# A change to a kernel

A Trainium2 kernel in Tile. Each change is traced through the code before it is run; then its result is given, and at the end why.

## The inputs

From the reference program:

~~~python
D_MODEL = 1024
BATCH = 1
SEQ = 256
DEPTH = 2
GRID_W = 64
CTX_LEN = 256
HEAD_DIM = 64
Q_BLOCK = 128
D_FF = 2816
N_MOD = 9
ROPE_BASE = 10000.0
EPS = 1e-6
NEG = -1e30
A_HEADS = 8
A_KV_HEADS = 2
A_WINDOW = 128
B_HEADS = 4
B_V_DIM = 2 * HEAD_DIM
C_HEADS = 8
C_Q_RANK = 768
C_KV_RANK = 256
C_NOPE = 64
C_ROPE = 32
C_V = 64
D_HEADS = 8
D_WIN_ROWS = 8
D_WIN_COLS = 16
N_EVEN = (DEPTH + 1) // 2
N_ODD = DEPTH // 2
AB_SPLITS = (A_HEADS * HEAD_DIM, B_HEADS * 2 * HEAD_DIM, A_KV_HEADS * HEAD_DIM, A_KV_HEADS * HEAD_DIM, B_HEADS * 2 * HEAD_DIM, B_HEADS * B_V_DIM)
AB_Q_WIDTH = AB_SPLITS[0] + AB_SPLITS[1]
AB_IN = sum(AB_SPLITS)
AB_OUT = A_HEADS * HEAD_DIM + B_HEADS * B_V_DIM
CD_SPLITS = (C_Q_RANK, D_HEADS * HEAD_DIM, C_KV_RANK + C_ROPE, D_HEADS * HEAD_DIM, D_HEADS * HEAD_DIM)
CD_Q_WIDTH = CD_SPLITS[0] + CD_SPLITS[1]
CD_IN = sum(CD_SPLITS)
CD_OUT = C_HEADS * C_V + D_HEADS * HEAD_DIM
NORM_EPS = 1e-6
D_FF_2 = 2752
A_HEADS_2 = 6
A_WIDTH = 384
def setup_inputs(seed=0):
    out = dict(first_inputs(seed))
    for name, value in second_inputs(seed + 1).items():
        if name != "x":
            out[name + "_2"] = value
    return out
def setup_inputs(seed=0):
    import zlib
    import numpy as np
    out = dict(_drawn_inputs(seed))
    spreads = {}
    factors = {'a_q_norm': 8.0,
     'a_k_norm': 8.0,
     'a_sink': 8.0,
     'b_q_norm': 4.565,
     'b_k_norm': 4.424,
     'b_lambda_q1': 6.615,
     'b_lambda_k1': 8.0,
     'b_lambda_q2': 5.075,
     'b_lambda_k2': 7.941,
     'c_q_a_norm': 8.0,
     'c_kv_a_norm': 5.801,
     'c_q_nope_norm': 8.0,
     'c_q_rope_norm': 8.0,
     'c_k_nope_norm': 8.0,
     'c_k_rope_norm': 8.0,
     'd_q_norm': 8.0,
     'd_k_norm': 8.0,
     'd_rpb': 3.79,
     'ffn1_norm_2': 2.958,
     'rwkv_k_k_2': 7.21,
     'rwkv_k_a_2': 4.365,
     'rwkv_ln_w_2': 5.464,
     'rwkv_ln_b_2': 8.0,
     'rwkv_vres_mu_2': 11.185,
     'rwkv_v0_2': 16.687,
     'dsa_kv_norm_2': 6.484,
     'ffn2_norm_2': 4.386,
     'final_norm_2': 7.886}
    for name, (base, spread) in spreads.items():
        noise = np.random.default_rng([zlib.crc32(name.encode()), seed]).standard_normal(out[name].shape)
        drawn = base * np.exp(spread * noise) if base else spread * noise
        out[name] = jnp.asarray(drawn.astype(out[name].dtype))
    for name, factor in factors.items():
        out[name] = (out[name] * factor).astype(out[name].dtype)
    return out
~~~

## The kernel

This version passes the check below. Parts that the changes do not touch are left out, as marked.

~~~python
import math
from contextlib import ExitStack
import numpy as np
import concourse.bass as bass
import concourse.tile as tile
from concourse import mybir
from concourse._compat import with_exitstack
from concourse.masks import make_identity
F32 = mybir.dt.float32
F32R = mybir.dt.float32r
I32 = mybir.dt.int32
AF = mybir.ActivationFunctionType
OP = mybir.AluOpType
AX = mybir.AxisListType
PSUM = bass.MemoryType.PSUM
P = 128
D = 1024
KT = D // P
S = 256
T2 = 2 * S
NF = 22
NH = NF // 2
CH = 2048
EPS = 1e-6
NEG = -1e30
ROW_SPEC = [("a_q_norm", 64), ("a_k_norm", 64), ("b_q_norm", 64), ("b_k_norm", 64), ("b_lambda_q1", 64),
# ... lines 27 to 29 left out
COL_SPEC = [("b_sub_norm", 1), ("c_q_a_norm", 6), ("c_kv_a_norm", 2), ("final_norm", 8), ("v0", 3)]
# ... lines 31 to 33 left out
CON_SPEC = [("bones", P), ("far", P), ("swap", P), ("lt", 64), ("le", 64), ("eye", 64), ("lvl", 6 * 64),
            ("rcos", S), ("rsin", S),
            ("dec", 4 * S)]
CON_A = 3 * P + 9 * 64
FAR = -3e38
TAKEN = -3.3e38
N_SLOT = 18
LANES = {"gi": 8, "gx": 4}
N_RKV = 9
BANKS = {"mm": 3, "pj": 2, "pr": 1, "ax": 2}
TURN = ("mm", "pj", "mm", "pr", "mm", "pj")
def offsets(spec):
    o, n = {}, 0
    for name, w in spec:
        o[name] = (n, n + w)
        n += w
    return o, n
ROW, ROW_N = {}, []
# ... lines 52 to 55 left out
COL, COL_N = offsets(COL_SPEC)
CON, CON_N = offsets(CON_SPEC)
LAM0 = 0.8 - 0.6 * math.exp(-0.3 * 0)
class Net:
    def __init__(s, ctx, tc, a):
        s.tc, s.nc, s.a, s.ctx = tc, tc.nc, a, ctx
        nc = s.nc
        s.cst = ctx.enter_context(tc.tile_pool(name="cst", bufs=1))
        s.ps = ctx.enter_context(tc.tile_pool(name="ps", bufs=1, space=PSUM))
        s.ident = s.cst.tile([P, P], F32, name="ident")
        make_identity(nc, s.ident)
        s.ones = s.cst.tile([P, P], F32, name="ones")
# ... lines 68 to 70 left out
        s.sqa, s.rs, s.rcs = [None, None], [None, None], [None, None]
        s.epst = s.cst.tile([P, 1], F32, name="epst")
        nc.vector.memset(s.epst, EPS)
        s.epsg = s.cst.tile([P, 1], F32, name="epsg")
        nc.vector.memset(s.epsg, 64e-5)
        s.colt = s.cst.tile([P, COL_N], F32, name="colt")
        nc.sync.dma_start(s.colt, a["colc"])
        s.colh = s.cst.tile([P, COL_N], F32, name="colh")
        nc.vector.tensor_scalar(s.colh, s.colt, 0.5, None, op0=OP.mult)
    def block(s, ctx, name, n_raw, n_spl):
        s.wraw = ctx.enter_context(s.tc.tile_pool(name=name + "raw", bufs=n_raw))
        s.wspl = ctx.enter_context(s.tc.tile_pool(name=name + "spl", bufs=n_spl))
        s.nrm = ctx.enter_context(s.tc.tile_pool(name=name + "nrm", bufs=1))
        s.small = ctx.enter_context(s.tc.tile_pool(name=name + "small", bufs=4))
        s.hp = ctx.enter_context(s.tc.tile_pool(name=name, bufs=1))
    def bank(s, tag, n):
        return s.ps.tile([P, 512], F32, name=tag, tag=tag, bufs=BANKS[tag])[:, :n]
    def mm(s, n=512):
        s.turn = (s.turn + 1) % len(TURN)
        return s.bank(TURN[s.turn], n)
    def ax(s, n=512):
        return s.bank("ax", n)
    def raw(s, src, n):
        t = s.wraw.tile([P, CH], F32, name="wr", tag="wr")
        s.nc.sync.dma_start(t[:, :n], src)
        return t
    def chunk(s, src, n=CH, unit=P):
        t = s.raw(src, n)
        size = -(-n // unit // 4) * unit
        parts = []
        for a in range(0, n, size):
            m = min(size, n - a)
            h = s.wspl.tile([P, CH // 4], F32R, name="wh", tag="wh")
            l = s.wspl.tile([P, CH // 4], F32R, name="wl", tag="wl")
            s.split(h[:, :m], l[:, :m], t[:, a:a + m])
            parts.append((h, l))
        def w(a, m=P):
            i, a = a // size, a % size
            return tuple(v[:, a:a + m] for v in parts[i])
        return w
    def split(s, h, l, x):
        s.nc.scalar.activation(h, x, AF.Copy)
        s.nc.vector.tensor_tensor(l, x, h.bitcast(F32), OP.subtract)
    def mm3(s, out, l, r, start, stop):
        nc = s.nc
        (lh, ll), (rh, rl) = l, r
        nc.tensor.matmul(out, lh, rh, start=start, stop=False)
        nc.tensor.matmul(out, lh, rl, start=False, stop=False)
        nc.tensor.matmul(out, ll, rh, start=False, stop=stop)
    def sq_add(s, dt, u):
        nc = s.nc
        x = s.x[u][:, dt]
        if dt == 0:
            s.sqa[u] = (s.hp if u else s.cst).tile([P, S], F32, name=f"sqa{u}", tag=f"sqa{u}", bufs=1)
            nc.scalar.activation(s.sqa[u], x, AF.Square)
        else:
            t = s.nrm.tile([P, S], F32, name="sqt", tag="h1", bufs=3)
            nc.scalar.activation(t, x, AF.Square)
            nc.vector.tensor_tensor(s.sqa[u], s.sqa[u], t, OP.add)
        if dt == KT - 1:
            s.rs[u] = s.cst.tile([P, S], F32, name=f"rs{u}", tag=f"rs{u}", bufs=1)
            s.rcs[u] = s.cst.tile([P, 4], F32, name=f"rc{u}", tag=f"rc{u}", bufs=1)
            nc.scalar.activation(s.rs[u], s.rstd(s.sqa[u], D, out=s.rcs[u]), AF.Copy)
    def token_rstd(s, acc, n, heads=1, eps=EPS, out=None, tag=None, floor=None):
# ... lines 135 to 140 left out
        r = s.small.tile([P, 8], F32, name="rc", tag=f"rc{tag}")[:, :2 * m] if out is None else out
# ... lines 142 to 148 left out
    def rsqrt(s, r, v, tag):
        V = s.nc.vector
        n = v.shape[-1]
        i = s.small.tile([P, 8], I32, name="ri", tag=f"ri{tag}")[:, :n]
        a = s.small.tile([P, 8], F32, name="ra", tag=f"ra{tag}")[:, :n]
        V.tensor_scalar(i, v.bitcast(I32), 1, None, op0=OP.logical_shift_right)
        V.tensor_scalar(r.bitcast(I32), i, -1.0, float(0x5f3759df), op0=OP.mult, op1=OP.add)
        for _ in range(3):
            V.tensor_tensor(a, r, r, OP.mult)
            V.scalar_tensor_tensor(a, a, -0.5, v, op0=OP.mult, op1=OP.mult)
            V.scalar_tensor_tensor(r, a, 1.5, r, op0=OP.add, op1=OP.mult)
        return r
    def rstd(s, acc, n, heads=1, tag=None, **kw):
        nc = s.nc
        r = s.token_rstd(acc, n, heads, tag=tag, **kw)
        T = acc.shape[-1]
        q = s.bank(tag, T) if tag else s.ax(T)
        w = P // heads
        for t in range(T // P):
            for h in range(heads):
                nc.tensor.matmul(q[h * w:(h + 1) * w, t * P:(t + 1) * P],
                                 r[:, 2 * t + h:2 * t + h + 1].to_broadcast([P, w]), s.ident,
                                 start=True, stop=True, tile_position=(0, h * w))
        return q
    def mod_setup(s):
        nc = s.nc
        s.cv = s.hp.tile([P, KT, 2], F32, name="cv")
        nc.sync.dma_start(s.cv, s.a["cT"])
        nc.scalar.activation(s.cv, s.cv, AF.Silu)
        s.bmod = s.hp.tile([P, 2, 72], F32, name="bmod")
        nc.sync.dma_start(s.bmod, s.a["bmodT"])
        s.mod = [s.hp.tile([P, 72, 2], F32, name=f"mod{l}") for l in range(2)]
    def mods(s, l, i):
        nc = s.nc
        pick = s.mp.tile([P, 2, 32], F32, name="pick", tag="pick")
# ... lines 184 to 186 left out
        acc = [s.mp.tile([P, D], F32, name=f"macc{u}", tag=f"macc{u}") for u in range(2)]
        for k0 in range(0, KT, 2):
            w = s.mp.tile([P, CH], F32, name="wm", tag="wm", bufs=2).rearrange("p (k c) -> p k c", k=2)
# ... lines 190 to 207 left out
        m = s.nrm.tile([P, 512], F32, name="mrow", tag="t1", bufs=2)[:, :S]
# ... lines 209 to 222 left out
    def tick(s):
        while s.side:
            try:
                next(s.side[0])
                return
            except StopIteration:
                s.side.pop(0)
    def drain(s):
        while s.side:
            s.tick()
    def mcol(s, l, i, dt, u):
        return s.mod[l][:, 8 * i + dt, u:u + 1]
    def mod_h(s, l, i, units):
        nc = s.nc
        hh = s.hp.tile([P, KT, T2], F32R, name="hh", tag="hh")
        hl = s.hp.tile([P, KT, T2], F32R, name="hl", tag="hl")
        for u in range(units):
            for dt in range(KT):
                s.h_block(l, i, dt, u, hh, hl)
        return hh, hl
    def h_block(s, l, i, dt, u, hh, hl):
        nc = s.nc
        c = slice(u * S, (u + 1) * S)
        t = s.nrm.tile([P, S], F32, name="ht", tag="h1", bufs=3)
        x, sc, sh = s.x[u][:, dt], s.mcol(l, i + 1, dt, u), s.mcol(l, i, dt, u)
        if dt % 2:
            nc.vector.tensor_tensor(t, x, s.rs[u], OP.mult)
            nc.scalar.activation(t, t, AF.Identity, bias=sh, scale=sc)
            nc.scalar.activation(hh[:, dt, c], t, AF.Copy)
            nc.gpsimd.tensor_tensor(hl[:, dt, c], t, hh[:, dt, c].bitcast(F32), OP.subtract)
        else:
            nc.vector.scalar_tensor_tensor(t, x, sc, s.rs[u], op0=OP.mult, op1=OP.mult)
            nc.scalar.activation(hh[:, dt, c], t, AF.Identity, bias=sh)
            nc.vector.scalar_tensor_tensor(hl[:, dt, c], t, sh, hh[:, dt, c].bitcast(F32), op0=OP.add,
                                           op1=OP.subtract)
    def start(s):
        nc = s.nc
        c32 = s.mp.tile([P, KT, 32], F32, name="c32")
        nc.gpsimd.memset(c32, 0.0)
        nc.gpsimd.tensor_copy(c32[:, :, 0:2], s.cv)
        hh = s.hp.tile([P, KT, T2], F32R, name="hh", tag="hh")
        hl = s.hp.tile([P, KT, T2], F32R, name="hl", tag="hl")
        gus = [(s.mm(), s.mm()), (s.mm(), s.mm()), (s.mm(), s.mm())]
        todo = []
        for i in range(0, KT, 2):
            wm = []
            for v in range(2):
                w = (s.mp.tile([P, CH], F32, name="wm", tag="wm", bufs=2) if v else
                     s.wraw.tile([P, CH], F32, name="wr", tag="wr")).rearrange("p (k c) -> p k c", k=KT)
                c = v * D + i * P
                nc.sync.dma_start(w, s.a["w_mod"][0, :, c:c + 2 * P].rearrange("(k p) c -> p k c", p=P))
                wm.append(w)
            wr = s.wraw.tile([P, CH], F32, name="wr", tag="wr")[:, :1536].rearrange("p (j m c) -> p j m c", j=3, m=2)
            for j in range(3):
                nc.sync.dma_start(wr[:, j], s.a["f_gu"][0, j].rearrange("p (m c) -> p m c", m=2)[:, :, i * P:(i + 2) * P])
            p = s.ax(P)
            for k in range(KT):
                for j in range(4):
                    nc.tensor.matmul(p[32 * j:32 * j + 32], c32[:, k], wm[j // 2][:, k, j % 2 * P:j % 2 * P + P],
                                     start=(k == 0), stop=(k == KT - 1), tile_position=(0, 32 * j))
            m = s.nrm.tile([P, 512], F32, name="mrow", tag="t1", bufs=2)[:, :P]
            nc.scalar.activation(m, p, AF.Copy)
            q = s.ax(P)
            nc.tensor.transpose(q, m, s.ident)
            q = q.rearrange("p (v b m) -> p v b m", v=2, b=2)[:, :, :, 0:2]
            for v in range(2):
                dt = slice(8 * v + i, 8 * v + i + 2)
                nc.vector.scalar_tensor_tensor(s.mod[0][:, dt], q[:, v], float(v),
                                               s.bmod[:, 0, dt, None].to_broadcast([P, 2, 2]), op0=OP.add, op1=OP.add)
            for dt in (i, i + 1):
                for u in range(2):
                    s.h_block(0, 0, dt, u, hh, hl)
            todo.append((i, wr))
            if i:
                s.start_gu(gus, hh, hl, *todo.pop(0))
        s.start_gu(gus, hh, hl, *todo.pop(0))
        return hh, hl, gus
    def start_gu(s, gus, hh, hl, i, wr):
        for j in range(3):
            h, l = (s.wspl.tile([P, CH // 4], F32R, name=n, tag=n) for n in ("wh", "wl"))
            s.split(h, l, wr[:, j])
            for m in range(2):
                for k in range(2):
                    c = slice((2 * m + k) * P, (2 * m + k + 1) * P)
                    s.mm3(gus[j][m], (h[:, c], l[:, c]), (hh[:, i + k], hl[:, i + k]), i + k == 0, i + k == KT - 1)
    def ffn(s, gu, dn, hh, hl, units, upd, r=None, first=()):
        nc, tc = s.nc, s.tc
        T = units * S
        cols = [slice(0, T)]
        halves = [slice(u * S, (u + 1) * S) for u in range(units)]
        with tc.tile_pool(name="act", bufs=1) as ap:
            for half in range(2):
                acts = []
                for j in range(NH):
                    if half == 0 and j < len(first):
                        g, u = first[j]
                    else:
                        w = s.chunk(gu[half * NH + j])
                        g, u = s.mm(T), s.mm(T)
                        for c in (halves if half + j == 0 else cols):
                            for m, o in ((0, g), (1, u)):
                                for k in range(KT):
                                    s.mm3(o[:, c], w((m * KT + k) * P), (hh[:, k, c], hl[:, k, c]),
                                          k == 0, k == KT - 1)
                    sg = ap.tile([P, T], F32, name="sg", tag="sg", bufs=2)
                    a = ap.tile([P, T], F32, name="av", tag="av", bufs=2)
                    if r is None:
                        nc.scalar.activation(sg, g, AF.Silu)
                        nc.vector.tensor_tensor(a, u, sg, OP.mult)
                    else:
                        nc.vector.tensor_tensor(a, g, r, OP.mult)
                        nc.scalar.activation(sg, a, AF.Silu)
                        t = ap.tile([P, T], F32, name="tv", tag="tv", bufs=2)
                        nc.vector.tensor_tensor(t, u, r, OP.mult)
                        nc.vector.tensor_tensor(a, t, sg, OP.mult)
                    ah = ap.tile([P, T], F32R, name="ah", tag="ah", bufs=NH + 1)
                    al = ap.tile([P, T], F32R, name="al", tag="al", bufs=NH + 1)
                    s.split(ah, al, a)
                    acts.append((ah, al))
                    s.tick()
                split = half == 1 and units == 2
                for d0 in range(0, KT, 2):
                    ws = [s.chunk(dn[half, d0 + i], NH * P) for i in range(2)]
                    ps = [s.mm(T) for i in range(2)]
                    for c, i in ([(c, i) for c in halves for i in range(2)] if split and d0 == KT - 2
                                 else [(cols[0], i) for i in range(2)]):
                        for j, (ah, al) in enumerate(acts):
                            s.mm3(ps[i][:, c], ws[i](j * P), (ah[:, c], al[:, c]), j == 0, j == NH - 1)
                        for u in range(units):
                            if c.start <= u * S < c.stop:
                                upd(d0 + i, u, ps[i][:, u * S:(u + 1) * S], half == 1)
                    s.tick()
                    s.tick()
    def upd1(s, l, i):
        def f(dt, u, p, last):
            x = s.x[u][:, dt]
            s.nc.vector.scalar_tensor_tensor(x, p, s.mcol(l, i, dt, u), x, op0=OP.mult, op1=OP.add)
            if last:
                s.sq_add(dt, u)
        return f
    def row(s, name):
        return s.rowt[:, slice(*ROW[name])]
    def sigmoid(s, out, x, bias=0.0):
        s.nc.scalar.activation(out, x, AF.Tanh, bias=bias, scale=0.5)
        s.nc.vector.tensor_scalar(out, out, 0.5, 0.5, op0=OP.mult, op1=OP.add)
    def colhalf(s, name, i=0):
        o = COL[name][0] + i
        return s.colh[:, o:o + 1]
    def col(s, name, i=0):
        o = COL[name][0] + i
        return s.colt[:, o:o + 1]
    def head_norm(s, y, nh, d, gain, rope, t, w, out=None, bufs=2):
        nc = s.nc
        n = nh * d
        out = y.rearrange("p (h d) -> p h d", d=d) if out is None else out
        sq = w.tile([P, 512], F32, name="sq", tag="sq", bufs=bufs)[:, :n]
        nc.scalar.activation(sq, y, AF.Square)
        ss = s.small.tile([P, 16], F32, name="ss", tag="ss")[:, :nh]
        nc.vector.tensor_reduce(ss, sq.rearrange("p (h d) -> p h d", d=d), AX.X, OP.add)
        nc.scalar.activation(ss, ss, AF.Sqrt, bias=s.epst, scale=1.0 / d)
        nc.vector.reciprocal(ss, ss)
        y3 = y.rearrange("p (h d) -> p h d", d=d)
        nc.vector.tensor_tensor(y3, y3, ss[:, :, None].to_broadcast([P, nh, d]), OP.mult)
        if rope is None:
            nc.vector.tensor_tensor(out, y3, gain[:, None, :].to_broadcast([P, nh, d]), OP.mult)
            return y
        c, sn = rope
        o = w.tile([P, s.rw], F32, name="ro", tag="ro", bufs=bufs)[:, :n]
        r = w.tile([P, s.rw], F32, name="rr", tag="rr", bufs=bufs)[:, :n]
# ... lines 392 to 402 left out
    def rope_tables(s, tab, gain, d, name):
        nc = s.nc
        f = d // 4
        c = s.atc.tile([P, 2, d], F32, name=name + "c", tag=name + "c")
        sn = s.atc.tile([P, 2, d], F32, name=name + "s", tag=name + "s")
# ... lines 408 to 414 left out
        return c, sn
    def blocks_T(s, y, nb, tag="ax"):
        p = s.bank(tag, 512)
        for b in range(nb):
            s.nc.tensor.transpose(p[:, b * P:(b + 1) * P], y[:, b * P:(b + 1) * P], s.ident)
        return p[:, :nb * P].rearrange("p (b t) -> p b t", b=nb)
    def put_k(s, ke, ko, p, t):
        c = slice(t * P, (t + 1) * P)
        s.nc.scalar.activation(ke[0:64, :, c], p[0:64], AF.Copy)
        s.nc.vector.tensor_copy(ko[64:128, :, c], p[64:128])
    def zeroed(s, pool, nb, n, name):
        ke = pool.tile([P, nb, n], F32, name=name + "e", tag=name + "e")
        ko = pool.tile([P, nb, n], F32, name=name + "o", tag=name + "o")
        s.nc.gpsimd.memset(ke[64:128], 0.0)
        s.nc.gpsimd.memset(ko[0:64], 0.0)
        return ke, ko
    def in_proj(s, wd, groups, hh, hl, post, w):
        nc = s.nc
        at = 0
        for name, n, tiles in groups:
# ... lines 435 to 446 left out
    def out_proj(s, wd, yh, yl, units, upd):
        T = units * S
        halves = [slice(u * S, (u + 1) * S) for u in range(units)]
        for c in range(4):
            w = s.chunk(wd[c], CH, 256)
            ps = [s.mm(T) for j in range(2)]
            for t, j in ([(t, j) for t in halves for j in range(2)] if c == 3 else [(slice(0, T), j) for j in range(2)]):
                for k in range(KT):
                    s.mm3(ps[j][:, t], w(k * 256 + j * P), (yh[k][:, t], yl[k][:, t]), k == 0, k == KT - 1)
                for u in range(units):
                    if t.start <= u * S < t.stop:
                        upd(2 * c + j, u, ps[j][:, u * S:(u + 1) * S], True)
    def exps(s, w, ss, nm, scale=1.0):
        den = s.small.tile([P, 2], F32, name="den", tag="den")
        out = []
        for e, sc in enumerate(ss):
            n = sc.shape[-1]
            p = w.tile([P, 512], F32, name="pe", tag="pe", bufs=4)[:, :n]
            s.nc.scalar.activation(p, sc, AF.Exp, bias=nm[:, e:e + 1], scale=scale, accum_out=den[:, e:e + 1])
            out.append(p)
        return out, den
    def p_T(s, p, pt, t, eng):
        nk = p.shape[-1] // P
        b = s.blocks_T(p, nk)
        c = slice(t * P, (t + 1) * P)
        if eng == 0:
            s.nc.scalar.activation(pt[:, :nk, c], b, AF.Copy)
        else:
            s.nc.vector.tensor_copy(pt[:, :nk, c], b)
    def mix0(s, hh, hl, upd):
        nc, tc = s.nc, s.tc
        s.rw = 512
        with ExitStack() as cx:
            s.atc = cx.enter_context(tc.tile_pool(name="atc", bufs=1))
            k = s.atc
            s.rowt = k.tile([P, ROW_N[0]], F32, name="rowt")
            nc.sync.dma_start(s.rowt, s.a["row0"])
            tab = k.tile([P, 2, 2, 64], F32, name="ropeh")
            nc.sync.dma_start(tab, s.a["rope_head"])
            msk = k.tile([P, 2, P], F32, name="wmask")
            nc.sync.dma_start(msk, s.a["win_mask"])
            gq = k.tile([P, 2, 64], F32, name="gq")
# ... lines 489 to 494 left out
            nsink = k.tile([P, 8], F32, name="nsink")
            nc.vector.tensor_scalar(nsink, s.row("a_sink"), -1.0, None, op0=OP.mult)
            lam = k.tile([P, 2], F32, name="lam")
            for i in range(2):
                t = k.tile([P, 64], F32, name=f"lt{i}")
# ... lines 500 to 502 left out
            nlam = k.tile([P, 1], F32, name="nlam")
            nc.vector.tensor_tensor(nlam, lam[:, 1:2], lam[:, 0:1], OP.subtract)
            nc.vector.tensor_scalar(nlam, nlam, -LAM0, None, op0=OP.add)
            gsub = k.tile([P, 1], F32, name="gsub")
            nc.vector.tensor_scalar(gsub, s.col("b_sub_norm"), 1.0 - LAM0, None, op0=OP.mult)
            qA = k.tile([P, 4, T2], F32, name="qA", tag="qA")
            qB = k.tile([P, 4, T2], F32, name="qB")
            kAe, kAo = s.zeroed(k, 1, T2, "kA")
            kBe, kBo = s.zeroed(k, 4, T2, "kB")
            vA = k.tile([P, 4, P], F32, name="vA")
            vB = k.tile([P, 4, 512], F32, name="vB")
            with tc.tile_pool(name="inp", bufs=1) as w:
                def post(name, t, p):
# ... lines 516 to 520 left out
                    y = w.tile([P, 512], F32, name="yr", tag="yr", bufs=3)[:, :n]
# ... lines 522 to 539 left out
            yh = s.hp.tile([P, KT, T2], F32R, name="yh", tag="hh")
            yl = s.hp.tile([P, KT, T2], F32R, name="yl", tag="hl")
            with tc.tile_pool(name="att", bufs=1) as w:
                for j in range(4):
                    for seg in range(2):
# ... lines 545 to 547 left out
                        pts = [w.tile([P, 4, S], F32, name=f"ptt{e}", tag=f"ptt{e}", bufs=2) for e in range(2)]
                        for t in range(2):
                            q = qA[:, j, seg * S + t * P:seg * S + (t + 1) * P]
                            sc, nm = [], s.small.tile([P, 2], F32, name="nm", tag="nm")
# ... lines 552 to 561 left out
                            es = s.small.tile([P, 2], F32, name="es", tag="es")
# ... lines 563 to 577 left out
                yb = k.tile([P, 4, T2], F32, name="yb", tag="qA")
                for h in range(4):
                    for seg in range(2):
                        nk = 4 if seg == 0 else 2
                        k0 = 4 - nk
                        pt = w.tile([P, 4, S], F32, name="ptt0", tag="ptt0", bufs=2)
                        for t in range(2):
                            q = qB[:, h, seg * S + t * P:seg * S + (t + 1) * P]
                            sc, nm = [], s.small.tile([P, 2], F32, name="nm", tag="nm")
# ... lines 587 to 602 left out
                for h in range(4):
                    sq = s.nrm.tile([P, T2], F32, name="ysq", tag="t1", bufs=2)
# ... lines 605 to 609 left out
    def mix1(s, hh, hl, upd):
        nc, tc = s.nc, s.tc
        s.rw = 256
        with ExitStack() as cx:
            s.atc = cx.enter_context(tc.tile_pool(name="atd", bufs=1))
            k = s.atc
            s.rowt = k.tile([P, ROW_N[1]], F32, name="rowt")
            nc.sync.dma_start(s.rowt, s.a["row1"])
            tab = k.tile([P, 2, 2, 32], F32, name="ropem")
# ... lines 619 to 621 left out
            gd = k.tile([P, 64], F32, name="gd")
            nc.vector.tensor_scalar(gd, s.row("d_q_norm"), 0.125, None, op0=OP.mult)
            qC = k.tile([P, 8, S], F32, name="qC")
            kC = k.tile([P, 8, T2], F32, name="kC")
            vC = k.tile([P, 4, 512], F32, name="vC")
            qDe, qDo = s.zeroed(k, 4, S, "qD")
            kD = k.tile([P, 4, T2], F32, name="kD")
            vD = k.tile([P, 4, 512], F32, name="vD")
            krt = k.tile([P, 4, 32], F32, name="krt")
            def latent(w, c0, nb, T, gain):
                lh = w.tile([P, nb, T], F32R, name="lh")
                ll = w.tile([P, nb, T], F32R, name="ll")
                acc = s.nrm.tile([P, T], F32, name="lacc", tag="t1", bufs=2)
                for b in range(nb):
# ... lines 636 to 645 left out
                    else:
                        t = s.nrm.tile([P, T], F32, name="lsq", tag="t1", bufs=2)
                        nc.scalar.activation(t, p, AF.Square)
                        nc.vector.tensor_tensor(acc, acc, t, OP.add)
                rc = w.tile([P, 2 * T // P], F32, name="rc")
                return lh, ll, s.token_rstd(acc, nb * P, out=rc)
            def put96(src, dst, t):
                c = slice(t * P, (t + 1) * P)
                for g in range(2):
                    p = s.ax()
                    for h in range(4):
                        nc.tensor.transpose(p[:96, h * P:(h + 1) * P], src[:, 4 * g + h, :], s.ident)
                    nc.scalar.activation(dst[:96, 4 * g:4 * g + 4, c],
                                         p[:96].rearrange("p (h t) -> p h t", h=4), AF.Copy)
            def raw_y(w, p, bufs=2, scale=1.0):
                y = w.tile([P, 512], F32, name="yr", tag="yr", bufs=bufs)[:, :p.shape[-1]]
                nc.scalar.activation(y, p, AF.Copy, scale=scale)
                return y
            with tc.tile_pool(name="inq", bufs=1) as w:
# ... lines 665 to 674 left out
                for t in range(2):
                    tt = slice(t * P, (t + 1) * P)
                    q96 = w.tile([P, 8, 96], F32, name="q96", tag="q96", bufs=1)
# ... lines 678 to 685 left out
            with tc.tile_pool(name="ind", bufs=1) as w:
# ... lines 687 to 706 left out
                dkt = [w.tile([P, 8, 64], F32, name=f"dk{t}") for t in range(4)]
                s.in_proj(s.a["cd_in"], [("d0", 352, al), ("d1", 320, al), ("d2", 384, al), ("dq", 512, (0, 1))],
                          hh, hl, post, w)
            with tc.tile_pool(name="ink", bufs=1) as w:
                lh, ll, rc = latent(w, 3, 2, T2, "c_kv_a_norm")
                wc = s.chunk(s.a["c_ukv"])
                for t in range(4):
# ... lines 714 to 720 left out
                    k96 = w.tile([P, 8, 96], F32, name="k96", tag="k96", bufs=1)
# ... lines 722 to 724 left out
            yh = s.hp.tile([P, KT, T2], F32R, name="yh", tag="hh")
            yl = s.hp.tile([P, KT, T2], F32R, name="yl", tag="hl")
            with tc.tile_pool(name="atu", bufs=1) as w:
                for j in range(8):
                    mla = j < 4
                    yp = s.ax(S)
                    pts = [w.tile([P, 4, S], F32, name=f"ptt{e}", tag=f"ptt{e}", bufs=2) for e in range(2)]
                    if not mla:
                        bias = [w.tile([P, 2, S], F32, name=f"bia{e}", tag="bia", bufs=2) for e in range(2)]
                        for e in range(2):
                            nc.sync.dma_start(bias[e], s.a["d_bias"][2 * (j - 4) + e])
                    for t in range(2):
                        tt = slice(t * P, (t + 1) * P)
                        sc, nm = [], s.small.tile([P, 2], F32, name="nm", tag="nm")
# ... lines 739 to 764 left out
    def gain_h(s, name, l):
        nc = s.nc
        hh = s.hp.tile([P, KT, S], F32R, name="hh", tag="hh")
        hl = s.hp.tile([P, KT, S], F32R, name="hl", tag="hl")
        for dt in range(KT):
            g = s.col(f"{name}{l}", dt)
            nc.scalar.activation(hh[:, dt], s.x[0][:, dt], AF.Copy, scale=g)
            nc.vector.scalar_tensor_tensor(hl[:, dt], s.x[0][:, dt], g, hh[:, dt].bitcast(F32),
                                           op0=OP.mult, op1=OP.subtract)
        return hh, hl
    def upd2(s, scale):
        def f(dt, u, p, last):
            x = s.x[0][:, dt]
            s.nc.vector.scalar_tensor_tensor(x, p, scale, x, op0=OP.mult, op1=OP.add)
            if last:
                s.sq_add(dt, 0)
        return f
    def bones(s, rhs, tag="ax"):
        p = s.bank(tag, S)
        s.nc.tensor.matmul(p, s.m_bones, rhs, start=True, stop=True)
        return p
    def mix2(s, l, hh, hl, upd):
        nc, tc = s.nc, s.tc
        V = nc.vector
        with ExitStack() as cx:
            k = cx.enter_context(tc.tile_pool(name="mxc", bufs=1))
            con = k.tile([P, CON_A], F32, name="con")
            sm = k.tile([P, 1536], F32, name="sm")
            def cn(n):
                a, b = CON[n]
                return con[:, a:b]
# ... lines 796 to 799 left out
            def blk(i):
                if i % 2 == 0:
                    state["w"] = s.chunk(s.a["w_in_t"][l, i // 2])
                p = s.bank("pj", S)
                for kk in range(KT):
                    s.mm3(p, state["w"]((i % 2 * KT + kk) * P), (hh[:, kk], hl[:, kk]), kk == 0, kk == KT - 1)
                return p
            def one(name, bufs=1):
                return k.tile([P, S], F32, name=name, tag=name, bufs=bufs)
            def lerp(p, mu, out):
                nmu = s.small.tile([P, 1], F32, name="nmu", tag="nmu")
                V.tensor_scalar(nmu, mu, -1.0, 1.0, op0=OP.mult, op1=OP.add)
                t = k.tile([P, S + 1], F32, name="lt", tag="lt", bufs=1)
                nc.gpsimd.memset(t[:, 0:1], 0.0)
                V.tensor_tensor(t[:, 1:], p, r, OP.mult)
                d = one("ld")
                nc.scalar.activation(d, t[:, 1:], AF.Copy, scale=nmu)
                V.scalar_tensor_tensor(out, t[:, :S], mu, d, op0=OP.mult, op1=OP.add)
                return out
            def tmp(name, lane):
                return k.tile([P, S], F32, name=name, tag=lane, bufs=LANES[lane])
# ... lines 821 to 828 left out
            oh, ol = ([k.tile([P, S], F32R, name=f"{n}{b}") for b in range(6)] for n in ("oh", "ol"))
            def rwkv(pr, b0):
                x = [lerp(blk(b0 + i), s.col(f"mu{l}", 3 * i + pr), one("rkv", N_RKV)) for i in range(3)]
                s.rwkv(l, pr, x, la, iwmv, w2, v2, cn, k, oh[pr], ol[pr])
# ... lines 833 to 840 left out
            iq = k.tile([P, 4, S], F32, name="iq", tag="iq")
# ... lines 842 to 845 left out
            V.scalar_tensor_tensor(ct, ct, s.col(f"kv_norm{l}"), s.rstd(sq, P, tag="mm"), op0=OP.mult, op1=OP.mult)
            ck = k.tile([P, 2, P], F32, name="ck")
            nc.scalar.activation(ck, s.blocks_T(ct, 2, "mm"), AF.Copy)
            iw = k.tile([P, 2, 8], F32, name="iw")
            V.tensor_scalar(iw, s.blocks_T(iwmv, 2, "mm")[:, :, 0:8], 8.0 ** -0.5, None, op0=OP.mult)
            bias = []
            for t in range(2):
# ... lines 853 to 865 left out
                for i in range(8):
                    m8 = s.small.tile([P, 8], F32, name="m8", tag="m8")
                    V.max(m8, sc)
                    V.match_replace(sc, m8, sc, TAKEN)
                bi = k.tile([P, nk], F32, name=f"bi{t}")
# ... lines 871 to 873 left out
            qd = k.tile([P, 3, S], F32, name="qd")
            for b in range(3):
                V.tensor_tensor(qd[:, b], blk(14 + b), r, OP.mult)
            smd = k.tile([P, 1152], F32, name="smd", tag="iq")
# ... lines 878 to 880 left out
            for j in range(3):
                op_ = s.bank("mm", S)
                for e in range(2):
# ... lines 884 to 889 left out
                    nm, den = (s.small.tile([P, 2], F32, name=n, tag=n) for n in ("nm", "den"))
# ... lines 891 to 916 left out
            rot = k.tile([P, 2, S], F32, name="rot")
            nc.sync.dma_start(rot.rearrange("p a t -> p (a t)"), s.a["con2"][:, CON["rcos"][0]:CON["rsin"][1]])
            qr = k.tile([P, 2, S], F32, name="qr")
            kre, kro = s.zeroed(k, 2, S, "kr")
            gr = k.tile([P, 2, S], F32, name="gr")
# ... lines 922 to 939 left out
            vr = k.tile([P, 2, S], F32, name="vr")
# ... lines 941 to 947 left out
            yh = s.hp.tile([P, 2, S], F32R, name="yh", tag="hh")
            yl = s.hp.tile([P, 2, S], F32R, name="yl", tag="hl")
            oh += [yh[:, b] for b in range(2)]
            ol += [yl[:, b] for b in range(2)]
            dec = k.tile([P, 4 * S], F32, name="dec", tag="iq")
            nc.sync.dma_start(dec, s.a["con2"][:, slice(*CON["dec"])])
            for b in range(2):
                yp = s.bank("mm", S)
                for e in range(2):
                    h = 2 * b + e
                    st = k.tile([P, 384], F32, name="st", tag="st", bufs=2)
# ... lines 959 to 965 left out
                    for t in range(2):
                        for m in range(t + 1):
                            c = m * 256 + (t - m) * P
                            nc.tensor.matmul(yp[o, t * P:(t + 1) * P], vr[:, m, h * 64:(h + 1) * 64],
                                             st[:, c:c + P], start=(m == 0), stop=(m == t),
                                             tile_position=(0, 64 * e))
                sq, yr = tmp("sq", "gx"), tmp("yr", "gx")
                nc.scalar.activation(sq, yp, AF.Square)
                V.tensor_tensor(yr, yp, gr[:, b], OP.mult)
                V.tensor_tensor(yr, yr, s.rstd(sq, 64, 2, tag="mm"), OP.mult)
                s.split(oh[6 + b], ol[6 + b], yr)
            s.out_proj(s.a["w_out2"][l], oh, ol, 1, upd)
    def rwkv(s, l, pr, x, la, iwmv, w2, v2, cn, w, oh, ol):
        nc = s.nc
        V = nc.vector
        E5 = math.exp(-0.5)
        rows = [slice(64 * h, 64 * h + 64) for h in range(2)]
        def four(m):
            return m[:, None, :].to_broadcast([P, 4, 64])
        def nat(v):
            return v.rearrange("p (c t) -> p c t", c=4)
        def t1(name, bufs=1):
            return w.tile([P, S], F32, name=name, tag=name, bufs=bufs)
        def u(name):
            return nat(w.tile([P, S], F32, name=name, tag="u", bufs=N_SLOT))
        def mul(o, a, b, start=True, stop=True):
            for h, rr in enumerate(rows):
                nc.tensor.matmul(o[rr], a[rr], b[rr], start=start, stop=stop, tile_position=(64 * h, 64 * h))
        def prod(a, b):
            p = nat(s.ax(S))
            for c in range(4):
                mul(p[:, c], a[:, c], b[:, c])
            return p
        def turn(name, x):
            p = nat(s.ax(S))
            for c in range(4):
                mul(p[:, c], x[:, c], cn("eye"))
            o = u(name)
            nc.scalar.activation(o, p, AF.Copy)
            return o
# ... lines 1006 to 1009 left out
        else:
# ... lines 1011 to 1014 left out
            d = t1("tmp2")
            V.tensor_tensor(d, s.vfirst[:, pr], vt, OP.subtract)
            V.tensor_tensor(d, d, g, OP.mult)
            V.tensor_tensor(vt, vt, d, OP.add)
        p = s.bank("pr", S)
        nc.tensor.matmul(p, w2[:, 0, b], la, start=True, stop=True)
        sg = t1("sgw")
        s.sigmoid(sg, p, s.colhalf(f"w0{l}", pr))
        p = s.bank("pr", S)
        nc.tensor.matmul(p, w2[:, 1, b], la, start=True, stop=True)
        at = t1("at")
# ... lines 1026 to 1036 left out
        nc.scalar.activation(dd, cu, AF.Exp, scale=-E5)
        nc.scalar.activation(di, cu, AF.Exp, scale=E5)
        dcs = s.small.tile([P, 4], F32, name="dcs", tag="dcs")
        nc.gpsimd.tensor_copy(dcs, dd[:, 63:256:64])
        nc.scalar.activation(sg, sg, AF.Exp, scale=-E5)
        kk = t1("kk")
        sq = t1("tmp")
        nc.scalar.activation(sq, kt, AF.Square, scale=s.col(f"k_k{l}", pr))
# ... lines 1045 to 1048 left out
        V.scalar_tensor_tensor(kt, t, 1.0, kt, op0=OP.add, op1=OP.mult)
# ... lines 1050 to 1064 left out
        X = u("x")
# ... lines 1066 to 1070 left out
        V.tensor_tensor(tT, tT, four(cn("eye")), OP.add)
# ... lines 1072 to 1093 left out
        for c in range(4):
# ... lines 1095 to 1098 left out
            U = w.tile([P, 64], F32, name="U", tag="U", bufs=2)
            nc.scalar.activation(U, p, AF.Copy)
            if c < 3:
# ... lines 1102 to 1105 left out
                sn = w.tile([P, 64], F32, name="sn", tag="sn", bufs=3)
                if c == 0:
                    V.tensor_scalar(sn, p, dc, None, op0=OP.mult)
                else:
                    sd = w.tile([P, 64], F32, name="sd", tag="sd", bufs=2)
# ... lines 1111 to 1123 left out
        V.scalar_tensor_tensor(yT, yT, s.col(f"ln_w{l}", pr), s.rstd(sq, 64, 2, tag="ax", eps=64e-5),
                               op0=OP.mult, op1=OP.mult)
# ... lines 1126 to 1128 left out
    def finish(s, out):
        nc = s.nc
        r = s.rs[0]
        for t in range(2):
            o = s.hp.tile([P, D], F32, name="fo", tag="hh" if t == 0 else "hl")
            tt = slice(t * P, (t + 1) * P)
            for g in range(2):
                p = s.ax()
                for b in range(4):
                    dt = 4 * g + b
                    f = s.nrm.tile([P, P], F32, name="ff", tag="h1", bufs=3)
# ... lines 1140 to 1145 left out
def tile_net(ctx, tc, a):
    s = Net(ctx, tc, a)
    nc = s.nc
    s.x = [s.cst.tile([P, KT, S], F32, name="xx"), None]
    with ExitStack() as cx:
        s.block(cx, "b1", 3, 8)
        s.mod_setup()
        s.x[1] = s.hp.tile([P, KT, S], F32, name="xc")
# ... lines 1154 to 1158 left out
        for l in range(2):
            fg, fd = a["f_gu"], a["f_dn"]
            with tc.tile_pool(name="mods1", bufs=1) as s.mp:
# ... lines 1162 to 1171 left out
            with tc.tile_pool(name="mods2", bufs=1) as s.mp:
                s.ffn(fg[2 + l], fd[2 + l], *s.mod_h(l, 6, u), u, s.upd1(l, 8))
            assert not s.side
    with ExitStack() as cx:
        s.block(cx, "b2", 3, 6)
        s.vfirst = s.hp.tile([P, 3, S], F32, name="vfirst")
# ... lines 1178 to 1186 left out
def rope_tab(n, d):
    f = d // 4
    inv = np.float32(10000.0) ** (-np.arange(f, dtype=np.float32) / np.float32(f))
    t = np.arange(n)
    ang = np.stack([(t // 64).astype(np.float32)[:, None] * inv, (t % 64).astype(np.float32)[:, None] * inv], 1)
    c, sn = np.cos(ang), np.sin(ang)
    o = np.stack([np.stack([c, c], 2), np.stack([-sn, sn], 2)], 1).reshape(n // P, P, 2, d)
    return np.ascontiguousarray(o.transpose(1, 0, 2, 3)).astype(np.float32)
def win_mask():
    i, j = np.arange(P)[:, None], np.arange(P)[None, :]
    return np.ascontiguousarray(np.stack([np.where(j <= i, 0, NEG), np.where(j >= i, 0, NEG)], 1)).astype(np.float32)
def host_groups(w, groups):
    out = []
    for idx in groups:
        g = w[:, idx].reshape(2, 4, P, len(idx)).transpose(2, 0, 1, 3)
        out.append(g.reshape(P, -1))
    return np.ascontiguousarray(np.concatenate(out, 1))
def host_out(w):
    return np.ascontiguousarray(w.reshape(KT, P, 4, 256).transpose(2, 1, 0, 3)).reshape(4, P, CH)
def ab_groups():
    aq = np.concatenate([np.arange(64) + 64 * h for j in range(4) for h in (j, j + 4)])
    r = np.arange
    return [r(1024, 1280), aq, 1280 + r(512), 512 + r(512), 1792 + r(512)]
def ab_rows():
    return np.concatenate([np.arange(64) + 64 * h for j in range(4) for h in (j, j + 4)] + [512 + np.arange(512)])
def cd_groups():
    r = np.arange
    return [np.concatenate([1568 + r(320), 1536 + r(32)]), np.concatenate([1568 + 320 + r(192), 2080 + r(128)]),
            2080 + 128 + r(384), 768 + r(512)]
def host_blocks(w, blocks):
    out = np.stack([w[:, b].reshape(KT, P, P).transpose(1, 0, 2) for b in blocks])
    out = out.reshape(-1, 2, P, KT, P).transpose(0, 2, 1, 3, 4)
    return np.ascontiguousarray(out).reshape(-1, P, CH)
def host_uq(w):
    r = np.arange
    n = np.concatenate([96 * h + r(64) for h in range(8)])
    e = np.concatenate([96 * h + 64 + r(32) for h in range(8)])
    a = w[:, n].reshape(2, 3, P, 512).transpose(0, 2, 1, 3).reshape(2, P, 1536)
    b = w[:, e].reshape(1, 6, P, 256).transpose(0, 2, 1, 3).reshape(1, P, 1536)
    return np.ascontiguousarray(np.concatenate([a, b], 0))
def host_ukv(w):
    r = np.arange
    n = np.concatenate([128 * h + r(64) for h in range(8)] + [128 * h + 64 + r(64) for h in range(8)])
    return np.ascontiguousarray(w[:, n].reshape(2, P, 1024).transpose(1, 0, 2)).reshape(P, CH)
def host_bias(rpb):
    q, k = np.arange(S)[:, None], np.arange(S)[None, :]
    qr, qc, kr, kc = q // 64, q % 64, k // 64, k % 64
    c0 = np.clip(qc - 8, 0, 48)
    ok = (kc >= c0) & (kc < c0 + 16)
    idx = (kr - qr + 7) * 31 + np.clip(kc - qc, -15, 15) + 15
    idx = np.where(ok, idx, 15 * 31)
    flat = np.concatenate([rpb.reshape(8, -1), np.full((8, 1), NEG, rpb.dtype)], 1)
    return np.ascontiguousarray(flat[:, idx].reshape(8, 2, P, S).transpose(0, 2, 1, 3))
# ... lines 1240 to 1257 left out
def host_small(i, l):
    o = np.zeros((P, 2688), np.asarray(i["rwkv_w2_2"]).dtype)
    o[0:32, 0:384] = i["rwkv_w2_2"][l]
    o[32:64, 384:768] = i["rwkv_a2_2"][l]
    o[64:128, 768:1152] = i["rwkv_g2_2"][l]
    if l:
        o[32:48, 1152:1536] = i["rwkv_v2_2"][l - 1]
    for h in range(6):
        o[64 * (h % 2):64 * (h % 2) + 64, 1536 + P * h:1664 + P * h] = i["dsa_w_uk_2"][l][h]
        o[:, 2304 + 64 * h:2368 + 64 * h] = i["dsa_w_uv_2"][l][h]
    return o
def con2():
    q = np.arange(P)
    i, j = q[:, None], q[None, :]
    same = i // 64 == j // 64
# ... lines 1273 to 1285 left out
    c["dec"] = np.concatenate([f(d, g) for g in lg], 1)
    return np.ascontiguousarray(np.concatenate([np.asarray(c[n], np.float64) for n, _ in CON_SPEC], 1).astype(np.float32))
def host_rows(i, spec):
    v = np.concatenate([np.asarray(i[n]).reshape(-1) for n, _ in spec])
    return np.ascontiguousarray(np.broadcast_to(v, (P, len(v))))
def host_cols(i):
    d = {n: np.asarray(i[n]) for n in ("b_sub_norm", "c_q_a_norm", "c_kv_a_norm")}
    d["final_norm"] = np.asarray(i["final_norm_2"])
    d["v0"] = np.asarray(i["rwkv_v0_2"])
    for l in range(2):
# ... lines 1296 to 1302 left out
        d[f"mu_iw{l}"] = z
    c = [d[n].reshape(-1, P).T for n, w in COL_SPEC]
    return np.ascontiguousarray(np.concatenate(c, 1))
def host_gu(g, u):
    n, d, f = g.shape
    w = np.zeros((n, 2, d, NF * P), g.dtype)
    w[:, 0, :, :f] = g
    w[:, 1, :, :f] = u
    w = w.reshape(n, 2, KT, P, NF, P).transpose(0, 4, 3, 1, 2, 5)
    return np.ascontiguousarray(w).reshape(n, NF, P, CH)
def host_dn(w):
    n, f, d = w.shape
    z = np.zeros((n, NF * P, d), w.dtype)
    z[:, :f] = w
    z = z.reshape(n, 2, NH, P, KT, P).transpose(0, 1, 4, 3, 2, 5)
    return np.ascontiguousarray(z).reshape(n, 2, KT, P, NH * P)
def host(i):
    i = {k: np.asarray(v) for k, v in i.items()}
    r = np.arange
    cat = np.concatenate
    cd = i["cd_w_in"][0]
    wi = [host_w_in(i["w_in_2"][l], i["rwkv_vres_w_in_2"][l - 1] if l else None) for l in range(2)]
    x = np.stack([i[n][0].T.reshape(KT, P, S).transpose(1, 0, 2) for n in ("x", "ctx")])
    c = np.stack([i["c"][0], i["c_ctx"]], 1).reshape(KT, P, 2).transpose(1, 0, 2)
    o = {
        "xT": x, "cT": c, "bmodT": i["b_mod"].reshape(2, 72, P).transpose(2, 0, 1), "w_mod": i["w_mod"],
        "f_gu": host_gu(cat([i["ffn1_w_gate"], i["ffn2_w_gate"]]), cat([i["ffn1_w_up"], i["ffn2_w_up"]])),
        "f_dn": host_dn(cat([i["ffn1_w_down"], i["ffn2_w_down"]])),
        "row0": host_rows(i, ROW_SPEC[:9]), "row1": host_rows(i, ROW_SPEC[9:]), "colc": host_cols(i), "rope_head": rope_tab(S, 64), "rope_mla": rope_tab(S, 32),
        "win_mask": win_mask(), "ab_in": host_groups(i["ab_w_in"][0], ab_groups()),
        "ab_out": host_out(i["ab_w_out"][0][ab_rows()]), "cd_in": host_groups(cd, cd_groups()),
        "cd_out": host_out(i["cd_w_out"][0]),
        "cd_t": host_blocks(cd, [P * b + r(P) for b in range(6)] + [1280 + r(P), 1408 + r(P)]),
        "c_uq": host_uq(i["c_w_uq"][0]), "c_ukv": host_ukv(i["c_w_ukv"][0]), "d_bias": host_bias(i["d_rpb"][0]),
        "g_gu": host_gu(cat([i["ffn1_w_gate_2"], i["ffn2_w_gate_2"]]), cat([i["ffn1_w_up_2"], i["ffn2_w_up_2"]])),
        "g_dn": host_dn(cat([i["ffn1_w_down_2"], i["ffn2_w_down_2"]])),
        "con2": con2(), "small2": np.stack([host_small(i, l) for l in range(2)]),
        "w_in_t": np.stack([t for t, v in wi]), "w_in_v": np.stack([v for t, v in wi]),
        "w_out2": np.stack([host_out(i["w_out_2"][l]) for l in range(2)]),
    }
    return {k: np.ascontiguousarray(v) for k, v in o.items()}
def kernel(**inputs):
    import concourse.bacc as bacc
    from concourse.bass_utils import run_bass_kernel_spmd
    nc = bacc.Bacc("TRN2", target_bir_lowering=False, num_devices=1)
    arrays = host(inputs)
    a = {n: nc.dram_tensor(n, v.shape, mybir.dt.from_np(v.dtype), kind="ExternalInput").ap() for n, v in arrays.items()}
    a["out"] = nc.dram_tensor("out_0_dram", (S, D), F32, kind="ExternalOutput").ap()
    with tile.TileContext(nc) as tc:
        tile_net(tc, a)
    r = run_bass_kernel_spmd(nc, [arrays], core_ids=[0])
    return r.results[0]["out_0_dram"].reshape(1, S, D)
~~~

## The check

Each version is built for the chip and then run in the instruction-level simulator with its race detector on. The run must end, and the outputs must be finite and agree with the reference within bounds. A version can fail by a data race, a semaphore race, a deadlock, NaN or inf, wrong values, a read of memory that it has not written, or a refusal by the build. The simulator fills memory that was never written with NaN and refuses most reads of bytes that still belong to an earlier tile. Tile gives a tile its slot at its first write; tiles of one tag take their slots in the order in which the code first writes them, while other ready work may be reordered; a deadlock over slots is found when the kernel is built. The race detector takes semaphore waits and drains, with what follows from them, as order. Queue order serves between TensorE's matmuls and transposes, except in the row-tile case below; on another engine it does not order a compute instruction's write after an earlier compute instruction's read, whatever the distance. It also counts as data races, when nothing orders them, two engines on one PSUM bank and 32-partition quadrant, reads included; two matmuls from different row tiles of one tiling mode into one bank and quadrant; and two Pool instructions in which different Q7 cores both read or both write the same 16 partitions, the cores being counted from each operand's start partition. A wait on an engine's compute instruction covers its earlier compute instructions. Most reads of SBUF or PSUM bytes last written under another tensor's name are refused, padding included.

## Change 1, to the kernel above

~~~diff
--- before.py
+++ after.py
@@ -997,11 +997,13 @@
                 mul(p[:, c], a[:, c], b[:, c])
             return p
         def turn(name, x):
-            p = nat(s.ax(S))
-            for c in range(4):
-                mul(p[:, c], x[:, c], cn("eye"))
+            p = s.ax().rearrange("p (h c t) -> p h c t", h=2, c=4)
+            for h, rr in enumerate(rows):
+                for c in range(4):
+                    nc.tensor.transpose(p[0:64, h, c], x[rr, c], s.ident[rr, rr], tile_position=(64 * h, 0))
             o = u(name)
-            nc.scalar.activation(o, p, AF.Copy)
+            V.tensor_copy(o[0:64], p[0:64, 0])
+            nc.scalar.activation(o[64:128], p[0:64, 1], AF.Copy)
             return o
         b = slice(pr * P, (pr + 1) * P)
         rt, kt, vt = x
~~~

### Trace

1. The diff has one hunk, inside `turn` in `rwkv`.
 - `p` grows from `nat(s.ax(S))` (256 columns) to `s.ax()` (512 columns), viewed as `p (h c t)` with h=2, c=4, t=64; tag `ax`, `BANKS["ax"]` = 2.
 - `mul` against `cn("eye")` becomes `nc.tensor.transpose(p[0:64, h, c], x[rr, c], s.ident[rr, rr], tile_position=(64 * h, 0))`, with h as the outer loop.
 - One ScalarE copy of all of `p` becomes `V.tensor_copy(o[0:64], p[0:64, 0])` plus `nc.scalar.activation(o[64:128], p[0:64, 1], AF.Copy)`.
 - The SBUF tag `u` is untouched. No semaphore is written by hand.

2. Space and shapes. `bank` always allocates `[P, 512]` F32, which is 2048 bytes per partition, one bank. The old slice used half of it and the new one uses all of it. The view gives offsets h*256 + c*64: (0,0) is columns 0..63, (0,3) 192..255, (1,0) 256..319, (1,3) 448..511. The last ends at column 512, inside the bank. No pool grows.

3. Values. For h=0, c=0: the input is `x[0:64, 0]`, 64x64, with identity `ident[0:64, 0:64]`; the output is the transpose at partitions 0..63, columns 0..63. For h=1, c=3: the input is `x[64:128, 3]` with `ident[64:128, 64:128]`, a 64x64 diagonal block and so an identity; the output is at partitions 0..63, columns 448..511. The copies put `p[0:64, 0]`, shape [64,4,64], into `o[0:64]`, and `p[0:64, 1]` into `o[64:128]`. That is the layout the old `mul` gave, so the arithmetic agrees. `ident` is filled by `make_identity` in `__init__`.

4. Are the tile positions legal? The Trainium skill, on the tensor engine, takes the row position from where the SBUF operands start and the column position from where the output starts in PSUM. Trip h=1 has operands at 64 and output at 0, giving (64, 0), as written. Trip h=0 gives (0, 0). Both match. Whether `transpose` accepts the keyword `tile_position` is not shown; the printed `matmul` calls take it, and a transpose is a matmul with the transpose mode on.

5. Do the copies read unwritten bytes? Only partitions 0..63 of `p` are read, and eight transposes fill all 512 columns there. Partitions 64..127 stay unread. `o` gets both halves before any reader. ScalarE's output starts at 64 while its input starts at 0; the input is in PSUM and the output in SBUF, and both starts are quadrant boundaries.

6. VectorE and ScalarE now read one bank on quadrants 0 and 1. Can those reads meet? Tile serializes two different engines on one bank within one tensor, so this pair gets a semaphore order. The same mechanism orders both reads after the TensorE writes.

7. What orders the eight TensorE writes among themselves? The old code issued at (0,0) into partitions 0..63 and at (64,64) into partitions 64..127: different row tiles, but different quadrants. The new code issues, in order, four writes from row tile 0 and four from row tile 64, all with 64x64 tiles, hence one tiling mode. All eight land in partitions 0..63, quadrants 0 and 1, of the single bank behind `p`.

8. Could disjoint columns separate them? No: the collision is by bank and quadrant, and columns 192..255 and 256..319 share both. The PSUM page of the Trainium skill says that different row tiles may not access one bank at the same time, that software must synchronize them, and that measured violations raise the collision error or give silently wrong sums.

9. Could a wait stand between (h=0, c=3) and (h=1, c=0)? Nothing in the loop body but transposes is issued there; no other engine reads or writes `p` between them. Both read `x`, already produced as a whole tile, and the constant `ident`. Between two TensorE instructions Tile gives queue order only, which is not enough across row tiles. The check states the same exception. The suspicion holds at the first trip of h=1.

10. Weighing. Shapes, values, bank size and the evacuation reads hold. The remaining uncertainty is the unseen keyword of `transpose`, which would be a refusal by the build. The callers of `turn` lie in left-out lines. The row-tile conflict is met on every call, whatever the schedule, since nothing orders the two groups. The forecast is a data race, reported between a transpose at (0, 0) and one at (64, 0) in the same `ax` bank.

Verdict before the run: it fails with a data race (chance of passing: 5 in 100).

### Result

The version failed with a data race.

~~~text
PsumBankConflict: PSUM bank conflict (core 0): PE WRITE(ax_20266) and the earlier PE WRITE(ax_20266) both use PSUM bank 0, partitions 0-31, and nothing orders them: the earlier instruction is PE instruction #10988 and engine PE is only synchronized with PE instructions through #10961. PSUM collision: two Tensor Engine matmuls from different row tiles (stationary operands at SBUF partitions 0 and 64, tiling mode 64x128) write the same PSUM bank quadrant (partitions 0-63 and 0-63) without ordering. The PE array runs different row tiles of one tiling mode concurrently; on trn2 this is NRT error 1004 (PSUM_COLLISION) at 4 or more fp32 columns per matmul and silently wrong sums at 1-2 columns.
Prior Instruction I-20270 :  PE Matmult out=[dt.float32@ax_20266_set+192:[[512, 64], [1, 64]]] in=[dt.float32@ident_61_set:[[128, 64], [1, 64]], dt.float32@rkv_20185_set+192:[[256, 64], [1, 64]]] start_tensor_calc=True stop_tensor_calc=True is_transpose=True tile_size=(64, 64) tile_position=(0, 0) 
Current Instruction I-20271 :  PE Matmult out=[dt.float32@ax_20266_set+256:[[512, 64], [1, 64]]] in=[dt.float32@ident_61_set+8256:[[128, 64], [1, 64]], dt.float32@rkv_20185_set+16384:[[256, 64], [1, 64]]] start_tensor_calc=True stop_tensor_calc=True is_transpose=True tile_size=(64, 64) tile_position=(64, 0) 
~~~

## Trying a fix

Steps 7 to 9 found this fault. I-20270, at (0, 0) and column 192, is h=0, c=3; I-20271, at (64, 0) and column 256, is h=1, c=0. Both write partitions 0-63 of `ax_20266`. The h=1 outputs need other quadrants.

~~~diff
--- before.py
+++ after.py
@@ -1001,8 +1001,8 @@
             for h, rr in enumerate(rows):
                 for c in range(4):
-                    nc.tensor.transpose(p[0:64, h, c], x[rr, c], s.ident[rr, rr], tile_position=(64 * h, 0))
+                    nc.tensor.transpose(p[rr, h, c], x[rr, c], s.ident[rr, rr], tile_position=(64 * h, 64 * h))
             o = u(name)
             V.tensor_copy(o[0:64], p[0:64, 0])
-            nc.scalar.activation(o[64:128], p[0:64, 1], AF.Copy)
+            nc.scalar.activation(o[64:128], p[64:128, 1], AF.Copy)
             return o
         b = slice(pr * P, (pr + 1) * P)
~~~

The h=0 transposes write quadrants 0 and 1, the h=1 transposes quadrants 2 and 3, as the printed `mul` does at (0, 0) and (64, 64). Each copy reads exactly the half written for it, and the two engines read different quadrants. One `ax` bank per call remains, so slot pressure is unchanged. The remaining risk is a hidden fault in left-out callers or a refusal of the position (64, 64) for a transpose; both look small. Chance of passing: 91 in 100.

The patched version was refused by the build.

~~~text
DOES NOT COMPILE: (Matmult: I-20271)Source Kernel "kernel:"File "kernel.py",line 1003 [INTERNAL_ERROR] [NCC_IBIR151] PSUM partition on transpose matrix multiplication outputs must be 0, got partition 64 instead!
[cut]
~~~

### A second try, on top of the first

The conflict message is gone, but the first patch fell short: the build refuses it before a run. I-20271 is a Matmult at line 1003, and NCC_IBIR151 says that a transpose output must start at PSUM partition 0, not 64; the rest is cut. The patched `p[rr, h, c]` at h=1 is `p[64:128, 1, 0]`, which starts at 64. `mul` writes there lawfully because it is no transpose. So both row tiles must write partitions 0..63, and quadrants cannot part them. Their banks must: one PSUM tile per row tile. Two tiles of `ax`, with `BANKS["ax"]` = 2, would stall a caller that holds one, so h=0 keeps `ax` and h=1 takes `mm`, which has three and is not used in the printed lines of `rwkv`.

~~~diff
--- before.py
+++ after.py
@@ -998,11 +998,11 @@
             return p
         def turn(name, x):
-            p = s.ax().rearrange("p (h c t) -> p h c t", h=2, c=4)
+            ps = [nat(s.bank(tag, S)) for tag in ("ax", "mm")]
             for h, rr in enumerate(rows):
                 for c in range(4):
-                    nc.tensor.transpose(p[rr, h, c], x[rr, c], s.ident[rr, rr], tile_position=(64 * h, 64 * h))
+                    nc.tensor.transpose(ps[h][0:64, c], x[rr, c], s.ident[rr, rr], tile_position=(64 * h, 0))
             o = u(name)
-            V.tensor_copy(o[0:64], p[0:64, 0])
-            nc.scalar.activation(o[64:128], p[64:128, 1], AF.Copy)
+            V.tensor_copy(o[0:64], ps[0][0:64])
+            nc.scalar.activation(o[64:128], ps[1][0:64], AF.Copy)
             return o
         b = slice(pr * P, (pr + 1) * P)
~~~

All outputs start at partition 0, at positions (0, 0) and (64, 0), which the failing version carried into the simulator. Each bank sees one row tile and one reader, and a slot's next tile waits for that reader. PSUM stays at 3 + 2 + 1 + 2 = 8 banks, and `ax` use per call is one, as before. A deadlock would need three `mm` tiles held across `turn` in left-out lines, which is unlikely. Chance of passing: 91 in 100.

The patched version passed the check.

The pass bears out separate banks and the positions (0, 0) and (64, 0); the patched version was not run on a chip. It cures the fault, keeping the transposes and two-engine copies for one more bank per call. "Their banks must" is too strong: a wait between the groups also serves. Choosing `mm` over a second `ax` guessed at left-out callers. The first try's sentence that the h=1 outputs "need other quadrants" was false: another bank served, and the build refuses the h=1 quadrants to a transpose. The first patch's quadrants never reached the simulator.

## Why change 1 failed

The PSUM page of the Trainium skill leaves it to software to order writes from different row tiles into one bank and quadrant. Before the change, `mul` put its outputs at `o[rr]`, so quadrants parted them. The build's rule for a float32 transpose is narrower: its output starts at partition 0.

By the message, a chip would be harmed too: error 1004 comes from 4 fp32 columns per matmul, and these have 64. The failing version was not run on a chip.

The trace in hindsight. The forecast was right; steps 7 to 9 decided it and hold.

Step 4's doubt, whether `transpose` takes `tile_position`, is settled: both instructions in the first message carry it. Its position rule was not the whole of the build's demands, as the first try showed: a position that matches its operands can still be refused for a transpose.

Step 6 relied on Tile's same-bank serialization of two engines. The failing run shows nothing about those reads, and in the patched version the two copies read different banks. Step 10 noted that the callers of `turn` are left out, and the verdict did not need them; the second patch's choice of bank did.

To carry over. When a change gives row-tiled matmuls or transposes other row tiles, banks or output partitions, list each one's row tile, bank and quadrant: two row tiles of one tiling mode in one bank and quadrant need more than TensorE queue order, even at disjoint columns. A float32 transpose's output must also start at partition 0, so separate banks can part its row tiles where quadrants cannot.
